# A change to a kernel

A Trainium2 kernel in Tile. Each change is traced through the code before it is run; then its result is given, and at the end why.

## The inputs

From the reference program:

~~~python
D_MODEL = 1024
BATCH = 1
SEQ = 1024
DEPTH = 1
MEM_LEN = 256
SSM_GROUP = 16
SSM_WIDTH = 768
SSM_GROUPS = SSM_WIDTH // SSM_GROUP
SSM_STATE = 64
SSM_DT_MIN = 0.001
SSM_DT_MAX = 0.1
ATT_HEAD_DIM = 64
ATT_HEADS_PER_GROUP = 4
DILATION_PATTERN = ((128, 1), (512, 4), (2048, 16))
ATT_GROUPS = len(DILATION_PATTERN)
ATT_HEADS = ATT_GROUPS * ATT_HEADS_PER_GROUP
ATT_WIDTH = ATT_HEADS * ATT_HEAD_DIM
ATT_MERGED = ATT_HEADS_PER_GROUP * ATT_HEAD_DIM
ATT_SCALE = ATT_HEAD_DIM ** -0.5
ROT_DIM = ATT_HEAD_DIM // 4
ROPE_THETA = 500000.0
XATT_HEADS = 4
XATT_HEAD_DIM = D_MODEL // XATT_HEADS
XATT_SCALE = XATT_HEAD_DIM ** -0.5
D_FF = 4 * D_MODEL
DEEPNORM_ALPHA = (2 * DEPTH) ** 0.25
DEEPNORM_BETA = (8 * DEPTH) ** -0.25
LN_EPS = 1e-5
NEG_INF = -1e30
OFF_U = 0
OFF_Q = OFF_U + SSM_WIDTH
OFF_K = OFF_Q + ATT_WIDTH
OFF_V = OFF_K + ATT_WIDTH
OFF_GS = OFF_V + ATT_WIDTH
OFF_GA = OFF_GS + D_MODEL
IN_COLS = OFF_GA + D_MODEL
~~~

The reference program's inputs, by name, type and shape:

~~~text
x: float32 [1, 1024, 1024]
mem: float32 [1, 256, 1024]
positions: int32 [1, 1024]
ln_in_g: float32 [1024]
ln_in_b: float32 [1024]
w_in: float32 [1, 1024, 5120]
b_in: float32 [1, 5120]
ssm_log_dt: float32 [1, 48]
ssm_a_re: float32 [1, 48, 64]
ssm_a_im: float32 [1, 48, 64]
ssm_b_re: float32 [1, 48, 64, 16]
ssm_b_im: float32 [1, 48, 64, 16]
ssm_c_re: float32 [1, 48, 16, 64]
ssm_c_im: float32 [1, 48, 16, 64]
ssm_d: float32 [1, 768]
w_glu: float32 [1, 768, 2048]
b_glu: float32 [1, 2048]
w_att_up: float32 [1, 256, 1024]
w_mix_out: float32 [1, 1024, 1024]
b_mix_out: float32 [1, 1024]
ln1_g: float32 [1, 1024]
ln1_b: float32 [1, 1024]
w_xq: float32 [1, 1024, 1024]
w_xkv: float32 [1, 1024, 2048]
w_xo: float32 [1, 1024, 1024]
ln2_g: float32 [1, 1024]
ln2_b: float32 [1, 1024]
w_ff1: float32 [1, 1024, 4096]
b_ff1: float32 [1, 4096]
w_ff2: float32 [1, 4096, 1024]
b_ff2: float32 [1, 1024]
ln3_g: float32 [1, 1024]
ln3_b: float32 [1, 1024]
~~~

## The kernel

This version passes the check below. Parts that the changes do not touch are left out, as marked.

~~~python
from collections import deque
from contextlib import ExitStack
import numpy as np
import concourse.bass as bass
import concourse.tile as tile
from concourse import mybir
from concourse._compat import with_exitstack
FT = mybir.dt.float32
FR = mybir.dt.float32r
I32 = mybir.dt.int32
AF = mybir.ActivationFunctionType
OP = mybir.AluOpType
AX = mybir.AxisListType
PSUM = bass.MemoryType.PSUM
DRAM = bass.MemoryType.DRAM
SEQ = 1024
D = 1024
NT = SEQ // 128
KB = D // 128
MEM = 256
G = 48
ALPHA = 2.0 ** 0.25
ATT_SCALE = 0.125
XATT_SCALE = 0.0625
LN_EPS = 1e-5
NWH = 6
NRAW = 3
MAGIC = 12582912.0
def _split_bits(v, bits, n):
    parts = []
    rest = float(v)
    for _ in range(n - 1):
        e = int(np.floor(np.log2(abs(rest))))
        q = 2.0 ** (e - bits + 1)
        p = float(np.round(rest / q) * q)
        parts.append(p)
        rest -= p
    parts.append(float(np.float32(rest)))
    return parts
HALF_PI = _split_bits(np.pi / 2, 8, 4)
LN2 = _split_bits(np.log(2.0), 12, 3)
INV_FREQ = [float(np.float32(v)) for v in (
    np.float32(500000.0) ** (-np.arange(0, 16, 2, dtype=np.float32) / np.float32(16)))]
@with_exitstack
def block_kernel(ctx, tc, I, out, dbg=None):
    nc = tc.nc
    dbg = dbg or {}
    act, dve, pool, pe, sp = nc.scalar, nc.vector, nc.gpsimd, nc.tensor, nc.sync
    ctx.enter_context(tc.manual_schedule())
    def open_pool(name, side, **kw):
        p = tc.tile_pool(name=name, bufs=1, side=side, **kw)
        return p, p.__enter__()
    def close_pool(p):
        p.__exit__(None, None, None)
    con_c, con = open_pool("con", "left")
    win_c, win = open_pool("win", "left")
    act_c, actp = open_pool("actp", "left")
    ps_c, ps = open_pool("ps", "left", space=PSUM)
    dr_c, dr = open_pool("dr", None, space=DRAM)
    cst = con.tile([128, 514], FT, name="cst")
    ident = cst[:, 0:128]
# ... lines 62 to 65 left out
    cols = con.tile([128, 70], FT, name="cols")
    dcol = con.tile([128, G], FT, name="dcol")
    hbg = con.tile([128, 16], FT, name="hbg")
    hbz = con.tile([128, 8], FT, name="hbz")
    COL_U, COL_G, COL_GLU, COL_F1 = 0, 6, 22, 38
    def mmbank(shape=(128, 512)):
        return ps.tile(list(shape), FT, name="mm", tag="mm", bufs=4)
    def axbank(shape):
        return ps.tile(list(shape), FT, name="ax", tag="ax", bufs=4)
    def mm3(o, lh, ll, rh, rl, first, last):
        pe.matmul(o, lhsT=lh, rhs=rh, start=first, stop=False)
        pe.matmul(o, lhsT=lh, rhs=rl, start=False, stop=False)
        pe.matmul(o, lhsT=ll, rhs=rh, start=False, stop=last)
    class Stream:
        def __init__(self):
            self.req = []
            self.nd = self.ns = self.nu = 0
            self.raw = {}
            self.sp = {}
        def add(self, ap, n):
            self.req.append((ap, n))
        def pump(self, limit=10 ** 9):
            while True:
                moved = False
                while self.nd < min(len(self.req), limit) and self.nd - self.ns < NRAW:
                    ap, n = self.req[self.nd]
                    t = win.tile([128, 1024], FT, name="wraw", tag="wraw", bufs=NRAW)
                    sp.dma_start(t[:, :n], ap)
                    self.raw[self.nd] = t
                    self.nd += 1
                if self.ns < self.nd and self.ns - self.nu < NWH:
                    n = self.req[self.ns][1]
                    r = self.raw.pop(self.ns)
                    h = win.tile([128, 1024], FR, name="whi", tag="whi", bufs=NWH)
                    l = win.tile([128, 1024], FR, name="wlo", tag="wlo", bufs=NWH)
                    act.copy(h[:, :n], r[:, :n])
                    dve.tensor_sub(l[:, :n], r[:, :n], h[:, :n].bitcast(FT))
                    self.sp[self.ns] = (h, l)
                    self.ns += 1
                    moved = True
                if not moved:
                    return
        def get(self, ahead=0):
            i = self.nu + ahead
            if i not in self.sp:
                self.pump()
            return self.sp[i]
        def done(self):
            self.sp.pop(self.nu)
            self.nu += 1
    W = Stream()
    a_dr = dr.tile([8, 128, 2, 512], FT, name="a_dr")
    b_dr = dr.tile([8, 128, 2, 512], FT, name="b_dr")
    u_dr = dr.tile([128, G, 128], FT, name="u_dr")
    y_dr = dr.tile([128, G, 128], FT, name="y_dr")
    h_dr = dr.tile([NT, 128, D], FT, name="h_dr")
    at_dr = dr.tile([3, SEQ, 264], FT, name="at_dr")
    g_dr = dr.tile([16, 128, SEQ], FT, name="g_dr")
    for nm, n in (("wxk", 8), ("wxv", 8), ("wu", 6), ("wxqT", 8), ("wxo", 8)):
        for i in range(n):
            W.add(I[nm][i], 1024)
    for g in range(3):
        for i in range(4):
# ... lines 129 to 143 left out
    for hc in range(8):
        for i in range(4):
            W.add(I["wff1"][4 * hc + i], 1024)
        for i in range(4):
            W.add(I["wff2"][4 * hc + i], 1024)
    stp = con
    def rstd_of(mv):
        w = stp.tile([128, 4], FT, name="rs", tag="rs", bufs=3)
        v, a, y, t = (w[:, i:i + 1] for i in range(4))
        dve.tensor_scalar(v, mv[:, 1:2], LN_EPS, None, op0=OP.add)
        dve.tensor_scalar(a.bitcast(I32), v.bitcast(I32), 1, None, op0=OP.arith_shift_right)
        dve.tensor_scalar(y.bitcast(I32), a.bitcast(I32), -1.0, float(0x5F3759DF), op0=OP.mult, op1=OP.add)
        for _ in range(3):
            dve.scalar_tensor_tensor(t, y, v, y, op0=OP.mult, op1=OP.mult)
            dve.tensor_scalar(t, t, -0.5, 1.5, op0=OP.mult, op1=OP.add)
            dve.tensor_mul(y, y, t)
        dve.scalar_tensor_tensor(t, mv[:, 0:1], -1.0, y, op0=OP.mult, op1=OP.mult)
        return y, t
    def layer_norm(x, g, b, geng=pool):
        st = stp.tile([128, 2, 6], FT, name="bst", tag="bst", bufs=3)
        mv = stp.tile([128, 2], FT, name="bmv", tag="bmv", bufs=3)
        dve.bn_stats(st[:, 0, :], x[:, 0:512])
        dve.bn_stats(st[:, 1, :], x[:, 512:1024])
        dve.bn_aggr(mv, st)
        r, nm = rstd_of(mv)
        act.activation(x, x, AF.Identity, bias=nm, scale=r)
        geng.tensor_mul(x, x, g)
        pool.tensor_add(x, x, b)
    def split_ps(hi, lo, p):
        act.copy(hi, p)
        dve.tensor_sub(lo, p, hi.bitcast(FT))
    def transpose_in(x, ah, al, t, kb0=0, nk=KB):
        for b in range(nk // 4):
            p = axbank((128, 4, 128))
            for k in range(4):
                pe.transpose(p[:, k, :], x[:, (4 * b + k) * 128:(4 * b + k + 1) * 128], ident)
            sl = (slice(None), slice(kb0 + 4 * b, kb0 + 4 * b + 4), slice(t * 128, t * 128 + 128))
            split_ps(ah[sl], al[sl], p)
    sides = []
    later = []
    def defer(n, f):
        later.append([n, f])
    def slot(tick=True):
        W.pump()
        for q in later:
            q[0] -= 1
        for q in [q for q in later if q[0] < 0]:
            later.remove(q)
            q[1]()
        if tick:
            for g in list(sides):
                if next(g, "end") == "end":
                    sides.remove(g)
    kv_c, kvp = open_pool("kv", "left")
    st_c, stl = open_pool("start", "right")
    mh = stl.tile([128, KB, MEM], FR, name="mh")
    ml = stl.tile([128, KB, MEM], FR, name="ml")
    hh = actp.tile([128, KB, SEQ], FR, name="acth", tag="acth")
    hl = actp.tile([128, KB, SEQ], FR, name="actl", tag="actl")
    xt = {}
    def load_x(t):
        xt[t] = stl.tile([128, D], FT, name="xt", tag="xt", bufs=3)
        sp.dma_start(xt[t], I["x"][t])
    xm = []
    for half in range(2):
        s = slice(4 * half, 4 * half + 4)
        xm.append(stl.tile([128, 4, MEM], FT, name="xt", tag="xt", bufs=3))
        sp.dma_start(xm[half], I["memT"][:, s])
        if half == 0:
            W.pump(1)
    for half in range(2):
        s = slice(4 * half, 4 * half + 4)
        act.copy(mh[:, s], xm[half])
        dve.tensor_sub(ml[:, s], xm[half], mh[:, s].bitcast(FT))
    W.pump(2)
    load_x(0)
    lng = stl.tile([128, D], FT, name="lng")
    lnb = stl.tile([128, D], FT, name="lnb")
    sp.dma_start(cst, I["cst"])
    W.pump(3)
    sp.dma_start(lng, I["ln_in_g"].to_broadcast([128, D]))
    sp.dma_start(lnb, I["ln_in_b"].to_broadcast([128, D]))
    W.pump(4)
    load_x(1)
    load_x(2)
    sp.dma_start(cols, I["cols"])
    sp.dma_start(dcol, I["dcol"])
    def ln_in(t):
        layer_norm(xt[t], lng, lnb)
    def ln_out(t):
        x = xt.pop(t)
        transpose_in(x, hh, hl, t)
        sp.dma_start(h_dr[t], x)
        if t + 3 < NT:
            load_x(t + 3)
    T = {}
    def make_tables(tab):
        T["rope_c"] = tab.tile([128, 24, 8], FT, name="rope_c")
        T["rope_s"] = tab.tile([128, 24, 8], FT, name="rope_s")
        T["PrR"] = tab.tile([128, G, 8], FT, name="PrR")
        T["PiR"] = tab.tile([128, G, 8], FT, name="PiR")
        T["Pr"] = tab.tile([128, G, 9], FT, name="Pr")
        T["Pi"] = tab.tile([128, G, 9], FT, name="Pi")
        T["Ebc"] = tab.tile([128, G, 16], FT, name="Ebc")
        T["Ebs"] = tab.tile([128, G, 16], FT, name="Ebs")
        T["Eac"] = tab.tile([128, G, 8], FT, name="Eac")
        T["Eas"] = tab.tile([128, G, 8], FT, name="Eas")
        T["r8"] = tab.tile([128, G], FT, name="r8")
        T["fr"] = tab.tile([128, G], FT, name="fr")
        T["fi"] = tab.tile([128, G], FT, name="fi")
        T["sfr"] = tab.tile([128, G], FT, name="sfr")
        T["sfi"] = tab.tile([128, G], FT, name="sfi")
    def ts(o, i, s1, op0, s2=None, op1=None, e=dve):
        if op1 is None:
            e.tensor_scalar(o, i, s1, None, op0=op0)
        else:
            e.tensor_scalar(o, i, s1, s2, op0=op0, op1=op1)
    def stt(o, a, s, b, op0, op1):
        dve.scalar_tensor_tensor(o, a, s, b, op0=op0, op1=op1)
    def pts(o, i, s1, op0, s2=None, op1=None, e=pool):
        ts(o, i, s1, op0, s2, op1, e)
    def mac(e, o, a, s, b, tmp):
        if e is dve:
            stt(o, a, s, b, OP.mult, OP.add)
        else:
            pts(tmp, a, s, OP.mult)
            pool.tensor_add(o, tmp, b)
    def exp_acc(e, o, x, w):
        a, k, r, p, t = w
        pts(a, x, 174.0, OP.min, -174.0, OP.max, e=e)
        pts(k, a, float(1.0 / np.log(2.0)), OP.mult, MAGIC, OP.add, e=e)
        pts(k, k, MAGIC, OP.subtract, e=e)
        mac(e, r, k, -LN2[0], a, t)
# ... lines 277 to 287 left out
        pts(p, p, 1.0, OP.add, e=e)
        yield
        pts(r, k, 0.5, OP.mult, MAGIC, OP.add, e=e)
        pts(r, r, MAGIC, OP.subtract, e=e)
        e.tensor_sub(k, k, r)
        for q in (r, k):
            pts(q, q, 127.0, OP.add, 8388608.0, OP.mult, e=e)
            e.tensor_copy(a.bitcast(I32), q)
            e.tensor_mul(p, p, a)
        e.tensor_copy(o, p)
    def sincos(e, so, co, x, w):
        k, r, q, t, h = w
        pts(k, x, float(2.0 / np.pi), OP.mult, MAGIC, OP.add, e=e)
        pts(k, k, MAGIC, OP.subtract, e=e)
        mac(e, r, k, -HALF_PI[0], x, t)
# ... lines 303 to 306 left out
        pts(t, t, MAGIC, OP.add, e=e)
        pts(t, t, MAGIC, OP.subtract, e=e)
        mac(e, k, t, -4.0, k, q)
        pts(h, k, 0.5, OP.mult, -0.25, OP.add, e=e)
        pts(h, h, MAGIC, OP.add, e=e)
        pts(h, h, MAGIC, OP.subtract, e=e)
# ... lines 313 to 328 left out
        pts(co, t, 1.0, OP.add, e=e)
# ... lines 330 to 340 left out
    def params(pp):
        bc = lambda a, n: a.rearrange("p (g o) -> p g o", o=1).to_broadcast([128, G, n])
        v = lambda a: a.rearrange("p a b -> p (a b)")
        posi = pp.tile([128, 24], I32, name="posi")
        sp.dma_start(posi, I["pos"])
        posf = pp.tile([128, 24], FT, name="posf")
        ab = pp.tile([128, 3, G], FT, name="ab")
        sp.dma_start(ab, I["ssm_a"])
        ang = pp.tile([128, 24, 8], FT, name="ang")
        w = [pp.tile([128, 8 * G], FT, name=f"scr{i}") for i in range(5)]
        wr = [pp.tile([128, 192], FT, name=f"wr{i}") for i in range(5)]
        rden = pp.tile([128, G], FT, name="rden")
        dw = pp.tile([128, G], FT, name="dw")
# ... lines 354 to 360 left out
        for _ in sincos(pool, v(T["rope_s"]), v(T["rope_c"]), v(ang), wr):
            pass
        yield
        dt = pp.tile([128, G], FT, name="dt")
        are, aim = ab[:, 1, :], ab[:, 2, :]
        yield from exp_acc(dve, dt, ab[:, 0, :], [t[:, :G] for t in w])
        mg = pp.tile([128, 2, G], FT, name="mg")
# ... lines 368 to 372 left out
        th = pp.tile([128, 8, G], FT, name="th")
        sn = pp.tile([128, 8, G], FT, name="sn")
        cn = pp.tile([128, 8, G], FT, name="cn")
# ... lines 376 to 398 left out
        n = 1
        while n < 8:
            m = min(n, 8 - n)
            a = [w[i][:, :G * m].rearrange("p (g o) -> p g o", o=m) for i in range(4)]
            br_, bi_ = (q[:, :, n:n + 1].to_broadcast([128, G, m]) for q in (T["Pr"], T["Pi"]))
            pool.tensor_mul(a[0], T["Pr"][:, :, 1:m + 1], br_)
            pool.tensor_mul(a[1], T["Pi"][:, :, 1:m + 1], bi_)
# ... lines 406 to 429 left out
    def mem_proj(nm, step):
        h_ = kvp.tile([128, 8, MEM], FR, name=nm + "h")
        l_ = kvp.tile([128, 8, MEM], FR, name=nm + "l")
        for i in range(8):
            wh, wl = W.get()
            wh, wl = (t.rearrange("p (k c) -> p k c", k=KB) for t in (wh, wl))
            p = mmbank()
            for k in range(KB):
                mm3(p[:, :MEM], wh[:, k, :], wl[:, k, :], mh[:, k, :], ml[:, k, :], k == 0, k == KB - 1)
            split_ps(h_[:, i, :], l_[:, i, :], p[:, :MEM])
            W.done()
            step(i)
            slot()
        return h_, l_
    def lnstep(base):
        def f(i):
            i += base
            if i % 3 == 0:
                ln_in(i // 3)
            elif i % 3 == 2 and i >= 5:
                ln_out((i - 5) // 3)
        return f
    kh_, kl_ = mem_proj("kh", lnstep(0))
    vh_, vl_ = mem_proj("vh", lnstep(8))
    for half in range(2):
        if half:
            close_pool(st_c)
            tab_c, tab = open_pool("tab", "right")
            make_tables(tab)
            par_c, parp = open_pool("par", "right")
            sides.append(params(parp))
        for b in range(6):
            wh, wl = W.get(0 if half else b)
            wh, wl = (t.rearrange("p (k c) -> p k c", k=KB) for t in (wh, wl))
            us = kvp.tile([128, 8, 64], FT, name="us", tag="us", bufs=2)
            p = mmbank()
            s = slice(512 * half, 512 * half + 512)
            for k in range(KB):
                mm3(p, wh[:, k, :], wl[:, k, :], hh[:, k, s], hl[:, k, s], k == 0, k == KB - 1)
            act.activation(us, p.rearrange("p (c j) -> p j c", j=8), AF.Identity,
                           bias=cols[:, COL_U + b:COL_U + b + 1], scale=1.0)
            if half:
                W.done()
            else:
                for t in {0: (4,), 1: (5,), 3: (6,), 5: (7,)}.get(b, ()):
                    ln_out(t)
                for t in {0: (6,), 2: (7,)}.get(b, ()):
                    ln_in(t)
            for g8 in range(8):
                sp.dma_start(u_dr.rearrange("(j ci) g c -> ci j g c", j=8)[:, :, 8 * b + g8, 64 * half:64 * half + 64],
                             us[16 * g8:16 * g8 + 16])
            slot()
    def abst():
        return kvp.tile([128, 512], FT, name="abst", tag="us", bufs=2)
    for cb in range(8):
        wh, wl = W.get()
        wh, wl = (t.rearrange("p (k c) -> p k c", k=KB) for t in (wh, wl))
        for ch in range(2):
# ... lines 488 to 494 left out
            ab = abst()
            act.copy(ab, p)
            sp.dma_start(a_dr[4 * ch + cb // 2, :, cb % 2, :], ab)
        W.done()
        slot()
    for c in range(2):
        for h in range(4):
            wh, wl = W.get()
            wh, wl = (t.rearrange("p (k c) -> p k c", k=2) for t in (wh, wl))
            for kh in range(2):
                p = mmbank()
                for k in range(2):
                    s = (slice(None), 2 * h + k, slice(kh * 128, kh * 128 + 128))
                    mm3(p, vh_[s], vl_[s], wh[:, k, :], wl[:, k, :], k == 0, k == 1)
                ab = abst()
                act.copy(ab, p)
                sp.dma_start(b_dr[4 * c + h, :, kh, :], ab)
            W.done()
            slot()
    while sides:
        slot()
    ts(hbg, cols[:, COL_G:COL_G + 16], 0.5, OP.mult)
    ts(hbz, cols[:, COL_GLU + 8:COL_GLU + 16], 0.5, OP.mult)
# ... lines 518 to 520 left out
    xe = ssm.tile([128, 4, 9, 16], FT, name="xe")
    cmx = [ssm.tile([128, 4, 10, 16], FT, name=f"cmx{i}") for i in range(2)]
    dts = ssm.tile([128, 4, 128], FT, name="dts")
    pool.memset(xe, 0.0)
    pool.memset(dts, 0.0)
    for t in cmx:
        pool.memset(t, 0.0)
    tt = lambda o, a, b, op: pool.tensor_tensor(o, a, b, op=op)
    def ssm_tables(b, d):
        gs = slice(4 * b, 4 * b + 4)
        raw = ssm.tile([128, 4, 4, 16], FT, name="sraw", tag="sraw", bufs=1)
        sp.dma_start(raw, I["ssm_bc"][b])
        U = ssm.tile([128, 4, 128], FT, name="U", tag="U", bufs=2)
        sp.dma_start(U, u_dr[:, gs, :])
        d["U"] = U
        f16 = lambda a: a[:, gs].rearrange("p (g o) -> p g o", o=1).to_broadcast([128, 4, 16])
        w = ssm.tile([128, 4, 4, 16], FT, name="sw", tag="sw", bufs=1)
        big = ssm.tile([128, 640], FT, name="sbig", tag="sbig", bufs=1)
# ... lines 539 to 549 left out
        bm = ssm.tile([128, 4, 8, 16], FT, name="bm", tag="bm", bufs=1)
# ... lines 551 to 568 left out
        ec = ssm.tile([128, 4, 8, 16], FT, name="ec", tag="ec", bufs=1)
        es = ssm.tile([128, 4, 8, 16], FT, name="es", tag="es", bufs=1)
# ... lines 571 to 580 left out
    def ssm_pe1(d):
# ... lines 582 to 584 left out
        bt = ssm.tile([128, 4, 128], FT, name="bt", tag="bt", bufs=1)
# ... lines 586 to 596 left out
    def ssm_pe2(b, d):
# ... lines 598 to 600 left out
        vd = ssm.tile([128, 4, 128], FT, name="vd", tag="vd", bufs=1)
        t2 = ssm.tile([128, 4, 128], FT, name="t2", tag="t2", bufs=1)
# ... lines 603 to 607 left out
        gt = ssm.tile([128, 4, 128], FT, name="gt", tag="gt", bufs=1)
# ... lines 609 to 611 left out
        t3 = ssm.tile([128, 4, 128], FT, name="t3", tag="t2", bufs=1)
# ... lines 613 to 617 left out
    def ssm_pe3(b, d):
        p = axbank((128, 4, 128))
        yo = ssm.tile([128, 4, 128], FT, name="yo", tag="vd", bufs=1)
        for g in range(4):
            pe.matmul(p[:, g, :], lhsT=dts[:, g, :], rhs=d["U"][:, g, :], start=True, stop=False)
            pe.matmul(p[:, g, 1:128], lhsT=d["cm"][:, g, 2:10, :].rearrange("p j o -> p (j o)"),
                      rhs=d["H"][:, g, 0:127], start=False, stop=True)
        for g in range(4):
            stt(yo[:, g, :], d["U"][:, g, :], dcol[:, 4 * b + g:4 * b + g + 1], p[:, g, :], OP.mult, OP.add)
        sp.dma_start(y_dr[:, 4 * b:4 * b + 4, :], yo)
    def ssm_side():
        ds = [dict() for _ in range(13)]
        for _ in ssm_tables(0, ds[0]):
            pass
        for _ in range(3):
            yield
        for b in range(12):
            ssm_pe1(ds[b])
            yield
            ssm_pe2(b, ds[b])
            if b < 11:
                for _ in ssm_tables(b + 1, ds[b + 1]):
                    pass
            yield
            yield
            ssm_pe3(b, ds[b])
            ds[b].clear()
            yield
    att_c, att = open_pool("att", "right")
    def tok(g, n):
        if g == 0:
            return 128 * n, 1, n > 0
        if g == 1:
            return n // 2 + 512 * (n % 2), 4, n % 2 > 0
        return n, 8, False
    class Tile_:
        pass
    def qkv_tile(g, n, bias):
        o = Tile_()
        o.g, o.n = g, n
        off, step, o.prev = tok(g, n)
        o.off, o.step = off, step
        sl = slice(off, off + 127 * step + 1, step)
        ws = [[t.rearrange("p (k c) -> p k c", k=2) for t in W.get(i)] for i in range(4)]
        wv = [[t.rearrange("p (k c) -> p k c", k=4) for t in W.get(4 + i)] for i in range(2)]
        last = n == 7
        p = mmbank()
        for k in range(KB):
            w = ws[k // 2]
            mm3(p, hh[:, k, sl], hl[:, k, sl], w[0][:, k % 2, :], w[1][:, k % 2, :], k == 0, k == KB - 1)
            if last and k % 2:
                W.done()
                W.pump()
        qk = att.tile([128, 8, 64], FT, name="qk", tag="qk", bufs=1)
        o.qk = qk
        dve.tensor_add(qk.rearrange("p h d -> p (h d)"), p, bias[:, 0:512])
        rt = att.tile([128, 2, 8, 2, 8], FT, name="rt", tag="rt", bufs=1)
        cb = T["rope_c"][:, 8 * g + n, :][:, None, None, :].to_broadcast([128, 8, 2, 8])
        sb = T["rope_s"][:, 8 * g + n, :][:, None, None, :].to_broadcast([128, 8, 2, 8])
        xr = qk[:, :, 0:16].rearrange("p h (a d) -> p h a d", a=2)
        dve.tensor_mul(rt[:, 0], xr, cb)
        dve.tensor_mul(rt[:, 1], xr, sb)
        dve.tensor_sub(xr[:, :, 0, :], rt[:, 0, :, 0, :], rt[:, 1, :, 1, :])
        dve.tensor_add(xr[:, :, 1, :], rt[:, 0, :, 1, :], rt[:, 1, :, 0, :])
        yield o
        p = mmbank()
        for k in range(KB):
            w = wv[k // 4]
            mm3(p[:, :256], hh[:, k, sl], hl[:, k, sl], w[0][:, k % 4, :], w[1][:, k % 4, :], k == 0, k == KB - 1)
            if last and k % 4 == 3:
                W.done()
                W.pump()
        o.v = att.tile([128, 256], FT, name="v", tag="v", bufs=4)
        dve.tensor_add(o.v, p[:, :256], bias[:, 512:768])
    def att_T(o):
        p = axbank((128, 4, 128))
        q = o.qk.rearrange("p (a h) d -> p a (h d)", a=4)
        for a in range(4):
            pe.transpose(p[:, a, :], q[:, a, :], ident)
        o.qkT = att.tile([128, 4, 128], FT, name="qkT", tag="qkT", bufs=3)
        act.copy(o.qkT, p)
    def att_S(o, pv):
        lo = 0 if o.prev else 128
        o.st = att.tile([128, 264], FT, name="st", tag="st", bufs=2)
        o.P = att.tile([128, 4, 256], FT, name="P", tag="P", bufs=1)
        nm = att.tile([128, 4], FT, name="nm", tag="nm", bufs=2)
        p = [axbank((128, 2, 256)) for _ in range(2)]
        for b in range(2):
            for a in range(0 if o.prev else 1, 2):
                for h2 in range(2):
                    r = slice(64 * h2, 64 * h2 + 64)
                    k = (o if a else pv).qkT
                    pe.matmul(p[h2][:, b, 128 * a:128 * a + 128], lhsT=o.qkT[r, b, :], rhs=k[r, 2 + b, :],
                              start=True, stop=True)
        for h in range(4):
            mk = mask_par if o.g == 2 else mask_band[:, lo:256]
            dve.tensor_tensor_reduce(out=o.P[:, h, lo:256], in0=p[h % 2][:, h // 2, lo:256], in1=mk, scale=1.0,
                                     scalar=-3e38, op0=OP.add, op1=OP.max, accum_out=o.st[:, 260 + h:261 + h])
        dve.tensor_scalar(nm, o.st[:, 260:264], -ATT_SCALE, None, op0=OP.mult)
        for h in range(4):
            act.activation(o.P[:, h, lo:256], o.P[:, h, lo:256], AF.Exp, bias=nm[:, h:h + 1], scale=ATT_SCALE,
                           accum_out=o.st[:, 256 + h:257 + h])
    def att_PT(o):
        lo = 0 if o.prev else 1
        o.PT = att.tile([128, 4, 2, 128], FT, name="PT", tag="PT", bufs=1)
        for b in range(2):
            p = axbank((128, 2, 2, 128))
            for h2 in range(2):
                for a in range(lo, 2):
                    pe.transpose(p[:, h2, a, :], o.P[:, 2 * b + h2, a * 128:a * 128 + 128], ident)
            eng = act.copy if b else dve.tensor_copy
            eng(o.PT[:, 2 * b:2 * b + 2, lo:2, :], p[:, :, lo:2, :])
    def att_PV(o, pv):
        p = axbank((128, 256))
        for h in range(4):
            hs = slice(64 * h, 64 * h + 64)
            if o.prev:
                pe.matmul(p[:, hs], lhsT=o.PT[:, h, 0, :], rhs=pv.v[:, hs], start=True, stop=False)
            pe.matmul(p[:, hs], lhsT=o.PT[:, h, 1, :], rhs=o.v[:, hs], start=not o.prev, stop=True)
        act.copy(o.st[:, 0:256], p)
        sp.dma_start(at_dr[o.g, o.off:o.off + 127 * o.step + 1:o.step, :], o.st)
    prevs = {}
    pend = deque()
    def att_flush(n):
        while len(pend) > n:
            pend.popleft()()
    sides.append(ssm_side())
    hist = []
    for g in range(3):
        bias = att.tile([128, 768], FT, name="bq", tag="bq", bufs=1)
        sp.dma_start(bias, I["b_qkv"][g:g + 1, :].to_broadcast([128, 768]))
        for n in range(8):
            gen = qkv_tile(g, n, bias)
            o = next(gen)
            hist.append(o)
            i = len(hist) - 1
            if i >= 3:
                att_PV(hist[i - 3], hist[i - 4] if i >= 4 else None)
            if i >= 2:
                att_PT(hist[i - 2])
            slot()
            next(gen, None)
            if i >= 1:
                att_S(hist[i - 1], hist[i - 2] if i >= 2 else None)
            att_T(o)
            slot()
    def att_tail():
        i = len(hist)
        for e in range(3):
            att_PV(hist[i - 3 + e], hist[i - 4 + e])
            if e < 2:
                att_PT(hist[i - 2 + e])
            if e < 1:
                att_S(hist[i - 1], hist[i - 2])
            yield
    g_tail = att_tail()
    sides.insert(0, g_tail)
    state = {"att": att_c, "ssm": ssm_c}
    def merge_side():
        yf_c, yf = open_pool("yf", "left")
        state["yf"] = yf_c
        ath = yf.tile([128, 2, SEQ], FR, name="ath")
        atl = yf.tile([128, 2, SEQ], FR, name="atl")
        yh = yf.tile([128, 6, SEQ], FR, name="yh")
        yl = yf.tile([128, 6, SEQ], FR, name="yl")
        state.update(ath=ath, atl=atl, yh=yh, yl=yl)
        def load(t):
            a = mg_p.tile([128, 3, 264], FT, name="am", tag="am", bufs=3)
            sp.dma_start(a, at_dr[:, 128 * t:128 * t + 128, :].rearrange("g p f -> p g f"))
            return a
        mg_c, mg_p = open_pool("mg", "right")
        state["mg"] = mg_c
        nxt = load(0)
        que = deque()
        def m_tail(t, a):
            p = axbank((128, 2, 128))
            for k in range(2):
                pe.transpose(p[:, k, :], a[:, 0, 128 * k:128 * k + 128], ident)
            s = slice(128 * t, 128 * t + 128)
            split_ps(ath[:, :, s], atl[:, :, s], p)
        for t in range(NT):
            a = nxt
            w = mg_p.tile([128, 32], FT, name="mw", tag="mw", bufs=2)
# ... lines 801 to 803 left out
            dve.tensor_max(M, M, a[:, 2, 260:264])
            dve.tensor_sub(dd, a[:, :, 260:264], M[:, None, :].to_broadcast([128, 3, 4]))
            act.activation(e, dd, AF.Exp, scale=ATT_SCALE)
            dve.tensor_mul(dd, e, a[:, :, 256:260])
            dve.tensor_add(den, dd[:, 0, :], dd[:, 1, :])
# ... lines 809 to 822 left out
        def y_a(i):
            b, jh = divmod(i, 2)
            y = mg_p.tile([128, 4, 128], FT, name="yb", tag="am", bufs=3)
            for g8 in range(8):
                sp.dma_start(y[16 * g8:16 * g8 + 16],
                             y_dr.rearrange("(j ci) g c -> ci j g c", j=8)[:, 4 * jh:4 * jh + 4, 8 * b + g8, :])
            return y
        def y_b(y):
            v = mg_p.tile([128, 4, 128], FT, name="yv", tag="yv", bufs=1)
            pool.tensor_mul(v, y, y)
            pool.tensor_scalar(v, v, 0.044715, 1.0, op0=OP.mult, op1=OP.add)
            pool.tensor_mul(v, v, y)
            return v
        def y_c(i, y, v):
            b, jh = divmod(i, 2)
            js = slice(4 * jh, 4 * jh + 4)
            act.activation(v, v, AF.Tanh, scale=float(np.sqrt(2.0 / np.pi)))
            dve.scalar_tensor_tensor(v, v, 1.0, y, op0=OP.add, op1=OP.mult)
            vp = v.rearrange("p j c -> p c j")
            yhb, ylb = (q[:, b, :].rearrange("p (c j) -> p c j", j=8)[:, :, js] for q in (yh, yl))
            act.activation(yhb, vp, AF.Copy, scale=0.5)
            dve.scalar_tensor_tensor(ylb, vp, 0.5, yhb.bitcast(FT), op0=OP.mult, op1=OP.subtract)
# ... lines 845 to 855 left out
    def launch_merge():
        if merged[0] or sides:
            return
        close_pool(state["att"])
        close_pool(state["ssm"])
        close_pool(tab_c)
        g = merge_side()
        sides.append(g)
        merged[0] = True
    sg_c, sgp = open_pool("sgp", "left")
    for b in range(16):
        wh, wl = W.get()
        wh, wl = (t.rearrange("p (k c) -> p k c", k=KB) for t in (wh, wl))
        for half in range(2):
# ... lines 870 to 873 left out
            sg = sgp.tile([128, 512], FT, name="sg", tag="sg", bufs=2)
# ... lines 875 to 889 left out
    xh = actp.tile([128, KB, SEQ], FR, name="acth", tag="acth")
    xl = actp.tile([128, KB, SEQ], FR, name="actl", tag="actl")
    for m in range(8):
        gl = {}
        for j in range(2):
            for half in range(2):
                gl[j, half] = mx.tile([128, 512], FT, name="gl", tag=f"gl{j}", bufs=1 if j else 2)
# ... lines 897 to 900 left out
        for half in range(2):
# ... lines 902 to 905 left out
            sb[half] = mx.tile([128, 512], FT, name="sb", tag="sb", bufs=2)
            act.activation(sb[half], p, AF.Tanh, bias=hbz[:, m:m + 1], scale=0.5)
            pool.tensor_scalar(sb[half], sb[half], 0.5, 0.5, op0=OP.mult, op1=OP.add)
        W.done()
        slot()
        wz = [t.rearrange("p (k c) -> p k c", k=KB) for t in W.get()]
        for half in range(2):
            p = mmbank()
# ... lines 914 to 918 left out
        W.done()
        slot()
        wz = [t.rearrange("p (k c) -> p k c", k=KB) for t in W.get()]
        for half in range(2):
            g2 = mx.tile([128, 512], FT, name="gl", tag="gl1", bufs=1)
# ... lines 924 to 929 left out
            dve.tensor_add(g2, g2, sb[half])
            act.copy(xh[:, m, s], g2)
            dve.tensor_sub(xl[:, m, s], g2, xh[:, m, s].bitcast(FT))
        W.done()
        slot()
    close_pool(mx_c)
    close_pool(state["yf"])
    nat_c, nat = open_pool("nat", "left")
    hn = nat.tile([128, NT, D], FT, name="hn")
    def nat_gemm(ah, al, evac):
        for c in range(2):
            for t in range(NT):
                ws = [[w.rearrange("p (k c) -> p k c", k=2) for w in W.get(i)] for i in range(4)]
                p = mmbank()
                sl = slice(128 * t, 128 * t + 128)
                for k in range(KB):
                    w = ws[k // 2]
                    mm3(p, ah[:, k, sl], al[:, k, sl], w[0][:, k % 2, :], w[1][:, k % 2, :], k == 0, k == KB - 1)
                    if t == NT - 1 and k % 2:
                        W.done()
                        W.pump()
                evac(c, t, p)
                slot()
    rows_c, rows = open_pool("rows", "right")
    def load_rows(*names):
        r = []
        for i, n in enumerate(names):
            t = rows.tile([128, D], FT, name=f"row{i}", tag=f"row{i}", bufs=1)
            sp.dma_start(t, I[n].to_broadcast([128, D]))
            r.append(t)
        return r
    for t in range(NT):
        sp.dma_start(hn[:, t, :], h_dr[t])
    g1, b1, bm_ = load_rows("ln1_g", "ln1_b", "b_mix")
    pool.tensor_scalar(bm_, bm_, 1.0 / ALPHA, None, op0=OP.mult)
    for t in range(NT):
        pool.tensor_add(hn[:, t, :], hn[:, t, :], bm_)
    def evac_mix(c, t, p):
        cs = slice(512 * c, 512 * c + 512)
        dve.scalar_tensor_tensor(hn[:, t, cs], hn[:, t, cs], ALPHA, p, op0=OP.mult, op1=OP.add)
        if c == 1:
            layer_norm(hn[:, t, :], g1, b1, dve)
            defer(3, lambda: transpose_in(hn[:, t, :], xh, xl, t))
    nat_gemm(xh, xl, evac_mix)
    ptp_c, ptp = open_pool("ptp", "right")
    ph = ptp.tile([128, 4, SEQ], FR, name="ph")
    pl = ptp.tile([128, 4, SEQ], FR, name="pl")
    def evac_xs(c, t, p):
        pp = rows.tile([128, 512], FT, name="pp", tag=f"row{(8 * c + t) % 3}", bufs=1)
        pv = p.rearrange("p (h m) -> p h m", h=2)
        w = stp.tile([128, 8], FT, name="xw", tag="xw", bufs=2)
        dve.reduce_max(w[:, 0:2], pv, axis=AX.X)
        dve.tensor_scalar(w[:, 2:4], w[:, 0:2], -XATT_SCALE, None, op0=OP.mult)
        for h in range(2):
            act.activation(pp[:, 256 * h:256 * h + 256], pv[:, h, :], AF.Exp, bias=w[:, 2 + h:3 + h], scale=XATT_SCALE,
                           accum_out=w[:, 4 + h:5 + h])
        dve.reciprocal(w[:, 6:8], w[:, 4:6])
        for h in range(2):
            dve.tensor_scalar(pp[:, 256 * h:256 * h + 256], pp[:, 256 * h:256 * h + 256], w[:, 6 + h:7 + h], None,
                              op0=OP.mult)
        if c == 0:
            defer(2, lambda: transpose_in(pp, ph, pl, t, 0, 4))
        else:
            defer(2, lambda: transpose_in(pp, xh, xl, t, 0, 4))
    nat_gemm(xh, xl, evac_xs)
    class Cat:
        def __init__(self, a, b):
            self.a, self.b = a, b
        def __getitem__(self, s):
            p, k, c = s
            return self.a[p, k, c] if k < 4 else self.b[p, k - 4, c]
    g2_, b2_, bf2 = load_rows("ln2_g", "ln2_b", "b_ff2")
    def tail_xo(t):
        transpose_in(hn[:, t, :], xh, xl, t)
        defer(5, lambda: dve.scalar_tensor_tensor(hn[:, t, :], hn[:, t, :], ALPHA, bf2, op0=OP.mult, op1=OP.add))
    def evac_xo(c, t, p):
        cs = slice(512 * c, 512 * c + 512)
        dve.scalar_tensor_tensor(hn[:, t, cs], hn[:, t, cs], ALPHA, p, op0=OP.mult, op1=OP.add)
        if c == 1:
            layer_norm(hn[:, t, :], g2_, b2_, dve)
            defer(3, lambda: tail_xo(t))
    nat_gemm(Cat(ph, xh), Cat(pl, xl), evac_xo)
    fh, fl = ph, pl
    for hc in range(8):
        if hc == 7:
            g3, b3 = load_rows("ln3_g", "ln3_b")
        for half in range(2):
            s = slice(512 * half, 512 * half + 512)
            for i in range(4):
                w = [t.rearrange("p (k c) -> p k c", k=KB) for t in W.get(0 if half else i)]
                p = mmbank()
                for k in range(KB):
                    mm3(p, w[0][:, k, :], w[1][:, k, :], xh[:, k, s], xl[:, k, s], k == 0, k == KB - 1)
                r = sgp.tile([128, 512], FT, name="sg", tag="sg", bufs=2)
                j = COL_F1 + 4 * hc + i
                act.activation(r, p, AF.Relu, bias=cols[:, j:j + 1], scale=1.0)
                pool.tensor_mul(r, r, r)
                act.copy(fh[:, i, s], r)
                dve.tensor_sub(fl[:, i, s], r, fh[:, i, s].bitcast(FT))
                if half:
                    W.done()
                slot()
        last = hc == 7
        for c, t in [(c, t) for t in range(NT) for c in range(2)] if last else [(c, t) for c in range(2) for t in range(NT)]:
            cs = slice(512 * c, 512 * c + 512)
            p = mmbank()
            sl = slice(128 * t, 128 * t + 128)
            ws = [[w.rearrange("p (k c) -> p k c", k=2) for w in W.get(2 * c * last + i)] for i in range(2)]
            for k in range(4):
                w = ws[k // 2]
                mm3(p, fh[:, k, sl], fl[:, k, sl], w[0][:, k % 2, :], w[1][:, k % 2, :], k == 0, k == 3)
                if t == NT - 1 and k % 2 and not last:
                    W.done()
                    W.pump()
            dve.tensor_add(hn[:, t, cs], hn[:, t, cs], p)
            if last and c == 1:
                layer_norm(hn[:, t, :], g3, b3, dve)
                sp.dma_start(out[128 * t:128 * t + 128, :], hn[:, t, :])
            slot()
    close_pool(ptp_c)
    close_pool(rows_c)
    close_pool(nat_c)
    close_pool(sg_c)
    close_pool(act_c)
    close_pool(win_c)
    close_pool(con_c)
    close_pool(ps_c)
    close_pool(dr_c)
def _layout(inputs):
    A = {k: np.asarray(v) for k, v in inputs.items()}
    f = np.float32
    c = np.ascontiguousarray
    def colblk(w):
        k, n = w.shape
        return c(w.reshape(k // 128, 128, n // 128, 128).transpose(2, 1, 0, 3).reshape(n // 128, 128, k))
    def natblk(w):
        k, n = w.shape
        return c(w.reshape(k // 256, 2, 128, n // 512, 512).transpose(3, 0, 2, 1, 4).reshape(-1, 128, 1024))
    w_in, b_in = A["w_in"][0], A["b_in"][0]
    o = {}
    o["x"] = c(A["x"].reshape(NT, 128, D))
    o["memT"] = c(A["mem"][0].T.reshape(KB, 128, MEM).transpose(1, 0, 2))
    pos = A["positions"][0]
    p = np.arange(128)
# ... lines 1074 to 1081 left out
    U, Q, K_, V, GS = 0, 768, 1536, 2304, 3072
    o["cols"] = c(np.concatenate([b_in[U:Q].reshape(6, 128), b_in[GS:].reshape(16, 128),
                                  A["b_glu"][0].reshape(16, 128), A["b_ff1"][0].reshape(32, 128)], 0).T)
    o["dcol"] = c(np.tile(A["ssm_d"][0].reshape(G, 16).T, (8, 1)))
    o["b_qkv"] = c(np.stack([np.concatenate([b_in[s + 256 * g:s + 256 * g + 256] for s in (Q, K_, V)])
                             for g in range(3)]))
    o["wxk"], o["wxv"] = colblk(A["w_xkv"][0][:, :D]), colblk(A["w_xkv"][0][:, D:])
# ... lines 1089 to 1101 left out
    o["wff2"] = c(np.concatenate([natblk(w2[512 * i:512 * i + 512]) for i in range(8)]))
    dup = lambda a: np.concatenate([a, a], 0)
    o["ssm_a"] = c(np.stack([np.broadcast_to(A["ssm_log_dt"][0], (128, G)), dup(A["ssm_a_re"][0].T),
                             dup(A["ssm_a_im"][0].T)], 1))
    br, bi = (A[k][0].transpose(1, 0, 2) for k in ("ssm_b_re", "ssm_b_im"))
    cr, ci = (A[k][0].transpose(2, 0, 1) for k in ("ssm_c_re", "ssm_c_im"))
    cat = lambda a, b: np.concatenate([a, b], 0)
    bc = np.stack([cat(br, bi), cat(bi, br), cat(cr, ci), cat(ci, cr)], 1)
    o["ssm_bc"] = c(bc.reshape(128, 4, 12, 4, 16).transpose(2, 0, 1, 3, 4))
# ... lines 1111 to 1120 left out
def kernel(**inputs):
    import concourse.bacc as _bacc
    from concourse.bass_utils import run_bass_kernel_spmd as _run
    nc = _bacc.Bacc("TRN2", target_bir_lowering=False, num_devices=1)
    arrays = {f"in_{k}_dram": a for k, a in _layout(inputs).items()}
    I = {k[3:-5]: nc.dram_tensor(k, a.shape, mybir.dt.from_np(a.dtype), kind="ExternalInput").ap()
         for k, a in arrays.items()}
    out = nc.dram_tensor("out_0_dram", (SEQ, D), FT, kind="ExternalOutput").ap()
    with tile.TileContext(nc) as tc:
        block_kernel(tc, I, out)
    r = _run(nc, [arrays], core_ids=[0])
    return r.results[0]["out_0_dram"].reshape(1, SEQ, D)
~~~

## The check

Each version is built for the chip and then run in the instruction-level simulator with its race detector on. The run must end, and the outputs must be finite and agree with the reference within bounds. A version can fail by a data race, a semaphore race, a deadlock, NaN or inf, wrong values, a read of memory that it has not written, or a refusal by the build. The simulator fills memory that was never written with NaN and refuses most reads of bytes that still belong to an earlier tile. Tile gives a tile its slot at its first write; tiles of one tag take their slots in the order in which the code first writes them, while other ready work may be reordered; a deadlock over slots is found when the kernel is built.

## Change 1, to the kernel above

~~~diff
--- before.py
+++ after.py
@@ -24,7 +24,7 @@
 XATT_SCALE = 0.0625
 LN_EPS = 1e-5
 NWH = 6
-NRAW = 3
+NSTART = 38
 MAGIC = 12582912.0
 def _split_bits(v, bits, n):
     parts = []
@@ -87,9 +87,12 @@
         def pump(self, limit=10 ** 9):
             while True:
                 moved = False
-                while self.nd < min(len(self.req), limit) and self.nd - self.ns < NRAW:
+                while self.nd < min(len(self.req), limit) and self.nd - self.ns < (3 if self.nd < NSTART else 2):
                     ap, n = self.req[self.nd]
-                    t = win.tile([128, 1024], FT, name="wraw", tag="wraw", bufs=NRAW)
+                    if self.nd < NSTART and self.nd % 3 == 2:
+                        t = kvp.tile([128, 1024], FT, name="wrx", tag="wrx", bufs=1)
+                    else:
+                        t = win.tile([128, 1024], FT, name="wraw", tag="wraw", bufs=2)
                     sp.dma_start(t[:, :n], ap)
                     self.raw[self.nd] = t
                     self.nd += 1
@@ -147,28 +150,31 @@
         for i in range(4):
             W.add(I["wff2"][4 * hc + i], 1024)
     stp = con
-    def rstd_of(mv):
-        w = stp.tile([128, 4], FT, name="rs", tag="rs", bufs=3)
-        v, a, y, t = (w[:, i:i + 1] for i in range(4))
-        dve.tensor_scalar(v, mv[:, 1:2], LN_EPS, None, op0=OP.add)
-        dve.tensor_scalar(a.bitcast(I32), v.bitcast(I32), 1, None, op0=OP.arith_shift_right)
-        dve.tensor_scalar(y.bitcast(I32), a.bitcast(I32), -1.0, float(0x5F3759DF), op0=OP.mult, op1=OP.add)
-        for _ in range(3):
-            dve.scalar_tensor_tensor(t, y, v, y, op0=OP.mult, op1=OP.mult)
-            dve.tensor_scalar(t, t, -0.5, 1.5, op0=OP.mult, op1=OP.add)
-            dve.tensor_mul(y, y, t)
-        dve.scalar_tensor_tensor(t, mv[:, 0:1], -1.0, y, op0=OP.mult, op1=OP.mult)
-        return y, t
-    def layer_norm(x, g, b, geng=pool):
-        st = stp.tile([128, 2, 6], FT, name="bst", tag="bst", bufs=3)
-        mv = stp.tile([128, 2], FT, name="bmv", tag="bmv", bufs=3)
-        dve.bn_stats(st[:, 0, :], x[:, 0:512])
-        dve.bn_stats(st[:, 1, :], x[:, 512:1024])
-        dve.bn_aggr(mv, st)
-        r, nm = rstd_of(mv)
-        act.activation(x, x, AF.Identity, bias=nm, scale=r)
-        geng.tensor_mul(x, x, g)
-        pool.tensor_add(x, x, b)
+    def ln_norm(xs):
+        n = len(xs)
+        st = stp.tile([128, 2, 2, 6], FT, name="bst", tag="bst", bufs=2)
+        mv = stp.tile([128, 2, 2], FT, name="bmv", tag="bmv", bufs=2)
+        w = stp.tile([128, 4, 2], FT, name="rs", tag="rs", bufs=2)
+        for i, x in enumerate(xs):
+            for j in range(2):
+                dve.bn_stats(st[:, i, j, :], x[:, 512 * j:512 * j + 512])
+        for i in range(n):
+            dve.bn_aggr(mv[:, i, :], st[:, i])
+        v, z, t, r = (w[:, i, :n] for i in range(4))
+        dve.tensor_scalar(v, mv[:, :n, 1], LN_EPS, None, op0=OP.add)
+        dve.tensor_scalar(z.bitcast(I32), v.bitcast(I32), -0.5, float(0x5F3759DF), op0=OP.mult, op1=OP.add)
+        for c in (3.0, 12.0, 768.0):
+            dve.tensor_mul(t, z, z)
+            dve.tensor_mul(t, t, v)
+            dve.scalar_tensor_tensor(z, t, -c, z, op0=OP.add, op1=OP.mult)
+        dve.tensor_scalar(r, z, -1.0 / 8192, None, op0=OP.mult)
+        dve.scalar_tensor_tensor(t, z, 1.0 / 8192, mv[:, :n, 0], op0=OP.mult, op1=OP.mult)
+        for i, x in enumerate(xs):
+            act.activation(x, x, AF.Identity, bias=w[:, 2, i:i + 1], scale=w[:, 3, i:i + 1])
+    def ln_affine(xs, g, b, geng):
+        for x in xs:
+            geng.tensor_mul(x, x, g)
+            pool.tensor_add(x, x, b)
     def split_ps(hi, lo, p):
         act.copy(hi, p)
         dve.tensor_sub(lo, p, hi.bitcast(FT))
@@ -202,12 +208,12 @@
     hl = actp.tile([128, KB, SEQ], FR, name="actl", tag="actl")
     xt = {}
     def load_x(t):
-        xt[t] = stl.tile([128, D], FT, name="xt", tag="xt", bufs=3)
+        xt[t] = stl.tile([128, D], FT, name="xt", tag="xt", bufs=4)
         sp.dma_start(xt[t], I["x"][t])
     xm = []
     for half in range(2):
         s = slice(4 * half, 4 * half + 4)
-        xm.append(stl.tile([128, 4, MEM], FT, name="xt", tag="xt", bufs=3))
+        xm.append(stl.tile([128, 4, MEM], FT, name="xt", tag="xt", bufs=4))
         sp.dma_start(xm[half], I["memT"][:, s])
         if half == 0:
             W.pump(1)
@@ -217,6 +223,7 @@
         dve.tensor_sub(ml[:, s], xm[half], mh[:, s].bitcast(FT))
     W.pump(2)
     load_x(0)
+    load_x(1)
     lng = stl.tile([128, D], FT, name="lng")
     lnb = stl.tile([128, D], FT, name="lnb")
     sp.dma_start(cst, I["cst"])
@@ -224,19 +231,24 @@
     sp.dma_start(lng, I["ln_in_g"].to_broadcast([128, D]))
     sp.dma_start(lnb, I["ln_in_b"].to_broadcast([128, D]))
     W.pump(4)
-    load_x(1)
     load_x(2)
+    load_x(3)
     sp.dma_start(cols, I["cols"])
     sp.dma_start(dcol, I["dcol"])
-    def ln_in(t):
-        layer_norm(xt[t], lng, lnb)
+    def ln_in(q):
+        xs = [xt[2 * q], xt[2 * q + 1]]
+        ln_norm(xs)
+        ln_affine(xs, lng, lnb, pool)
     def ln_out(t):
         x = xt.pop(t)
         transpose_in(x, hh, hl, t)
         sp.dma_start(h_dr[t], x)
-        if t + 3 < NT:
-            load_x(t + 3)
+        if t + 4 < NT:
+            load_x(t + 4)
     T = {}
+    def load_bq(g):
+        T["bq", g] = tab.tile([128, 768], FT, name="bq", tag="bq", bufs=2)
+        sp.dma_start(T["bq", g], I["b_qkv"][g:g + 1, :].to_broadcast([128, 768]))
     def make_tables(tab):
         T["rope_c"] = tab.tile([128, 24, 8], FT, name="rope_c")
         T["rope_s"] = tab.tile([128, 24, 8], FT, name="rope_s")
@@ -441,13 +453,14 @@
             step(i)
             slot()
         return h_, l_
+    LN_IN = {1: 0, 7: 1}
+    LN_OUT = {7: 0, 8: 1, 14: 2, 15: 3}
     def lnstep(base):
         def f(i):
-            i += base
-            if i % 3 == 0:
-                ln_in(i // 3)
-            elif i % 3 == 2 and i >= 5:
-                ln_out((i - 5) // 3)
+            if base + i in LN_IN:
+                ln_in(LN_IN[base + i])
+            if base + i in LN_OUT:
+                ln_out(LN_OUT[base + i])
         return f
     kh_, kl_ = mem_proj("kh", lnstep(0))
     vh_, vl_ = mem_proj("vh", lnstep(8))
@@ -456,6 +469,8 @@
             close_pool(st_c)
             tab_c, tab = open_pool("tab", "right")
             make_tables(tab)
+            load_bq(0)
+            load_bq(1)
             par_c, parp = open_pool("par", "right")
             sides.append(params(parp))
         for b in range(6):
@@ -471,10 +486,10 @@
             if half:
                 W.done()
             else:
-                for t in {0: (4,), 1: (5,), 3: (6,), 5: (7,)}.get(b, ()):
+                if b in (0, 2):
+                    ln_in(2 + b // 2)
+                for t in {3: (4, 5), 5: (6, 7)}.get(b, ()):
                     ln_out(t)
-                for t in {0: (6,), 2: (7,)}.get(b, ()):
-                    ln_in(t)
             for g8 in range(8):
                 sp.dma_start(u_dr.rearrange("(j ci) g c -> ci j g c", j=8)[:, :, 8 * b + g8, 64 * half:64 * half + 64],
                              us[16 * g8:16 * g8 + 16])
@@ -744,8 +759,9 @@
     sides.append(ssm_side())
     hist = []
     for g in range(3):
-        bias = att.tile([128, 768], FT, name="bq", tag="bq", bufs=1)
-        sp.dma_start(bias, I["b_qkv"][g:g + 1, :].to_broadcast([128, 768]))
+        bias = T["bq", g]
+        if g == 1:
+            load_bq(2)
         for n in range(8):
             gen = qkv_tile(g, n, bias)
             o = next(gen)
@@ -961,15 +977,22 @@
     for t in range(NT):
         sp.dma_start(hn[:, t, :], h_dr[t])
     g1, b1, bm_ = load_rows("ln1_g", "ln1_b", "b_mix")
-    pool.tensor_scalar(bm_, bm_, 1.0 / ALPHA, None, op0=OP.mult)
-    for t in range(NT):
-        pool.tensor_add(hn[:, t, :], hn[:, t, :], bm_)
+    def ln_pair(t, g, b, tail, n0, n1):
+        xs = [hn[:, t - 1, :], hn[:, t, :]]
+        def first():
+            ln_norm(xs)
+            defer(1, lambda: ln_affine(xs, g, b, dve))
+        def last():
+            tail(t - 1)
+            tail(t)
+        defer(n0, first)
+        defer(n1, last)
     def evac_mix(c, t, p):
         cs = slice(512 * c, 512 * c + 512)
         dve.scalar_tensor_tensor(hn[:, t, cs], hn[:, t, cs], ALPHA, p, op0=OP.mult, op1=OP.add)
-        if c == 1:
-            layer_norm(hn[:, t, :], g1, b1, dve)
-            defer(3, lambda: transpose_in(hn[:, t, :], xh, xl, t))
+        pool.tensor_add(hn[:, t, cs], hn[:, t, cs], bm_[:, cs])
+        if c == 1 and t % 2:
+            ln_pair(t, g1, b1, lambda u: transpose_in(hn[:, u, :], xh, xl, u), 1, 5)
     nat_gemm(xh, xl, evac_mix)
     ptp_c, ptp = open_pool("ptp", "right")
     ph = ptp.tile([128, 4, SEQ], FR, name="ph")
@@ -1005,9 +1028,8 @@
     def evac_xo(c, t, p):
         cs = slice(512 * c, 512 * c + 512)
         dve.scalar_tensor_tensor(hn[:, t, cs], hn[:, t, cs], ALPHA, p, op0=OP.mult, op1=OP.add)
-        if c == 1:
-            layer_norm(hn[:, t, :], g2_, b2_, dve)
-            defer(3, lambda: tail_xo(t))
+        if c == 1 and t % 2:
+            ln_pair(t, g2_, b2_, tail_xo, 0, 4)
     nat_gemm(Cat(ph, xh), Cat(pl, xl), evac_xo)
     fh, fl = ph, pl
     for hc in range(8):
@@ -1042,10 +1064,18 @@
                     W.done()
                     W.pump()
             dve.tensor_add(hn[:, t, cs], hn[:, t, cs], p)
-            if last and c == 1:
-                layer_norm(hn[:, t, :], g3, b3, dve)
-                sp.dma_start(out[128 * t:128 * t + 128, :], hn[:, t, :])
+            if last and c == 1 and (t % 2 or t == 6):
+                ts_ = [t] if t >= 6 else [t - 1, t]
+                xs = [hn[:, u, :] for u in ts_]
+                ln_norm(xs)
+                def fin(ts_=ts_, xs=xs):
+                    ln_affine(xs, g3, b3, dve)
+                    for u, x in zip(ts_, xs):
+                        sp.dma_start(out[128 * u:128 * u + 128, :], x)
+                defer(1, fin)
             slot()
+    while later:
+        slot()
     close_pool(ptp_c)
     close_pool(rows_c)
     close_pool(nat_c)
~~~

### Trace

1. The hunks in order.
 - `NRAW` goes and `NSTART = 38` comes. `pump` allows 3 raw tiles ahead below 38 and 2 after. Every third raw tile below 38 uses tag `wrx` in `kvp` (bufs 1); the others use `wraw` (bufs 2).
 - `rstd_of` and `layer_norm` become `ln_norm` (pairs) and `ln_affine`, with tags `bst`, `bmv`, `rs` at bufs 2.
 - `xt` goes to bufs 4 and loads are reordered; `ln_in` takes pairs; `load_bq` puts `bq` in `tab`, bufs 2.
 - `LN_IN`/`LN_OUT` schedules, the half-0 schedule and the attention bias are changed.
 - `bm_` is added in `evac_mix`; `ln_pair` defers; the final LN is paired, with a drain loop.

2. Does `self.nd < NSTART` stay inside the life of `kvp`? The requests are 8+8+6+8+8 = 38, indices 0 to 37, the last `wxo`. Request 37 is consumed in the `c`/`h` loop that reads `vh_`, while `kvp` is open. The first pump call is `W.pump(1)`, after `kv_c, kvp = open_pool("kv", "left")`. `kvp` is a closure variable assigned before that call, so the name resolves. The `wrx` indices are 2, 5, ..., 35, and all are split before use 37. The close of kv is in the omitted lines, but no `wrx` tile is made or read after that loop.

3. Can the raw slots deadlock? For nd below 38, at most 3 are outstanding, which are consecutive indices. Any three consecutive indices hold exactly one with residue 2 and two others, so 1 `wrx` and 2 `wraw` suffice. Tile nd waits for tile nd-3 of its class. With nd = 5, `wrx` needs index 2 split; nd-ns<3 means ns>=3, so it is already issued. For nd = 6, the `wraw` slots hold indices 3 and 4, and ns>=4 means index 3 has been split. At the border, nd = 38 needs ns>=37; `wraw` may hold 36 and 37, and 36 is split. At nd = 39, ns>=38 and 37 is split. Index 35 is `wrx`. No wait lies behind its own release.

4. Early pumps: `W.pump(1)` loads 0 and splits it, and moved is True, so it loops. `W.pump(2)`, `(3)` and `(4)` each do likewise. Index 2 goes to `wrx`. The DMAs on `sp` are in order and their slot waits are already satisfied.

5. `xt` with bufs 4: xm0, xm1, x0, x1 fill four. x2 waits for xm0's readers `act.copy` and `dve.tensor_sub`, written before it in code; x3 waits for xm1's. Both are [128,1024] in FT. x4 is loaded in `ln_out(0)`, after `transpose_in` and the store of x0. The store to `h_dr` precedes the load on `sp`, and its completion frees the slot.

6. LN schedule: `ln_in(0)` at step 1, `ln_in(1)` at step 7. `ln_out(0)` at 7 and `ln_out(1)` at 8, after `ln_in(0)`. `ln_out(2)` is at 14 and `ln_out(3)` at 15. `mem_proj` "vh" has base 8, so keys 8, 14 and 15 fall there. At half 0, b = 0: `ln_in(2)` needs xt[4], xt[5], loaded in `ln_out(0)`, `ln_out(1)`. At b = 2, `ln_in(3)` needs xt[6], xt[7], loaded in `ln_out(2)`, `(3)`. b = 3 outputs 4, 5; b = 5 outputs 6, 7.

7. Which `hh` columns does half 0 read? `s` = 0 to 512, tokens of tiles 0 to 3, all written by `ln_out(3)` at step 15, before b = 0. Half 1 reads 512 to 1024, tiles 4 to 7, written by b = 5 of half 0. The old schedule wrote tile 3 at i = 14, so the order is equivalent. `ident` is used at step 7, after `cst` is loaded.

8. Order within one step: at i = 7 `ln_in(1)` runs, then `ln_out(0)`. `ln_in(1)` puts activation on ACT waiting for x2, x3 statistics; these are loaded. `transpose_in(x0)` needs pool's affine for pair 0, issued at step 1. No cycle.

9. Does `ln_norm` compute rstd? The tile `w` is [128,4,2]; v = w[:,0,:n], z = w[:,1,:n], t = w[:,2,:n], r = w[:,3,:n]. The z seed: `z.bits = -0.5*bits(v) + 0x5F3759DF`. v's int32 is converted to fp32 (rounded to 24 bits) and the result converted back to int. The old code used the same arithmetic class after a shift. v about 1 has bits 0x3F800000; half is 0x1FC00000; the difference is 0x3F7759DF, about 0.966. Rounding moves it by some 64 units, harmless. v is positive.

10. The iterations: with y, Newton is y' = y(1.5 - 0.5 v y²) = -0.5 y (v y² - 3). The code sets z1 = (v z0² - 3) z0 = -2 y1. Then v z1² = 4 v y1², and (4 v y1² - 12) z1 = 4(v y1² - 3)(-2 y1) = -8 y1 (v y1² - 3) = 16 y2. Then v z2² = 256 v y2², minus 768 = 256(v y2² - 3), times 16 y2 gives 4096 y2 (v y2² - 3) = -8192 y3. The constants 3, 12 and 768 agree. `r = z * (-1/8192) = y3`. `t = z * (1/8192) * mean = -y3*mean`, the needed bias. Signs are right.

11. Operand check: `stt(z, t, -c, z, add, mult)` is (t - c)*z. In-place elementwise use on equal patterns is safe. `mv[:, :n, 1]` is [128,n] with step 2, matching v. `scalar_tensor_tensor(t, z, imm, mv[:, :n, 0], mult, mult)` has no in-place input. `bn_aggr(mv[:, i, :], st[:, i])`: st[:, i] is [128,2,6], the old form. `bias=w[:,2,i:i+1]` and `scale=w[:,3,i:i+1]` are [128,1]. For n = 1 the unused halves are not read. Bit-view dtypes follow the old y line, though the input is now v directly.

12. Do three buffers down to two lose anything? Each set is consumed by the activations of its own pair, all issued inside `ln_norm`; the next pair but one waits for these. Nothing deferred reads `w`: `ln_affine` reads only x, g and b.

13. `load_bq` refers to `tab`, which is assigned in `block_kernel` at half 1; the closure sees it. The calls come after that. `bq` 0 and 1 are loaded before par opens. The third, at g = 1, reuses the slot of bq 0. Its last reader is `next(gen, None)` at g = 0, n = 7, issued before. `bias = T["bq", g]` at g = 2 finds its key. `tab` closes in `launch_merge`, which returns without closing it until sides are empty. The printed closes are after attention in code.

14. Space: `con` changes from 3*(64+...) to 2*(96+...) bytes, if tiles are padded about the same. `win` loses one 4 KiB slot. `kvp` gains 4 KiB during the start, `stl` gains 4 KiB. `tab` gains 6 KiB while `att` loses 3 KiB. Net at start: win -4, kv +4, xt +4, so +4 KiB. Start phase in KiB: cst 2.0, cols/dcol/hb about 0.6, win 2*4+12*4 = 56, act 64, kv 4*8 = 32, wrx 4, us 2*2 = 4, right side mh, ml 16, xt 16, lng, lnb 8. The sum is about 203 plus small tiles. In bytes: win 57344, act 65536, kv 32768+4096+4096 = 40960, start 16384+16384+8192 = 40960, giving 204800. con: 2056+280+192+64+32 = 2624, plus bst 192, bmv 32, rs 64, and xw 2*32, about 2976, plus padding. The total is 207776 against about 208 KiB. It fits, with some 5 KB left if other con tiles are small; the omitted lines 62 to 65 appear to slice `cst`.

15. Half-1 phase: tab has rope 2*768, PrR/PiR 2*1536, Pr/Pi 2*1728, Ebc/Ebs 2*3072, Eac/Eas 2*1536, five of 192, giving 18240, and bq 6144: 24384. par: scr 5*1536, wr 5*768, ang 768, th/sn/cn 3*1536, others under 2 KB: about 19 KB, partly hidden. Together about 43.5 KB against the start pool's 40960. Left is 57344+65536+40960+2976 = 166816; about 212,800 less 166816 is about 46,000 bytes. Printed par: posi 96, posf 96, ab 576, ang 768, scr 7680, wr 3840, rden 192, dw 192, dt 192, mg 384, th, sn, cn 4608: 18624. With tab 24384 that is 43008, leaving about 3,000 for any hidden tiles. Per-tile padding to 32 bytes adds little. The old layout had 6144 more there. The attention phase: tab +6144, att -3072, win -4096, so net less.

16. Deferred work in `evac_mix`. The sum: before, hn held h + b_mix/ALPHA, then ALPHA*hn + p. Now ALPHA*h + p + b_mix. Equal, and the scaling of `bm_` is gone. `bm_[:, cs]` is read by pool up to c = 1, t = 7, before `evac_xs` reuses `row2` in code order.
 - `ln_pair` at t = 7: defer 1, then `first`, then `ln_affine` deferred 1, `last` deferred 5. After evac of t = 7, the slot decrements 1→0; the next slot gives -1 and runs first. These fall in `nat_gemm(xh, xl, evac_xs)`.

17. Does that next GEMM read `xh` before it is transposed? In evac_xs, c = 0, t = 6 reads xh columns of tile 6. Slot after mix t = 7: last n1 5→4. evac_xs slots: t0 3, t1 2, t2 1, t3 0, t4 -1, so it runs before t = 5's matmuls. Good for 6 and 7. Pair (4,5) was set at t = 5: slots t5 4, t6 3, t7 2, xs t0 1, t1 0, t2 -1, before t = 3. Pair (2,3): at t3 4, t4, t5, t6, t7 = 0, xs t0 -1, run after t0's matmuls and before t1. Pair (0,1): before xs. Every tile precedes its reader.
 - But transposes write `xh` while mix still reads it: c = 1, t later reads columns t only; tiles 0, 1 are finished. Fine.

18. Affine before transposes, and rows: g1, b1 live in row0, row1. `evac_xs` makes `pp` with tag row{(8c+t)%3}: t = 0 takes row0, whose holder g1 is still to be read by deferred `ln_affine` for pair (6,7). When? The slot after mix t7: first 1→0. The slot after xs t0: -1, runs `first`, which appends affine with 1. The slot after t1: 0; after t2: -1, affine runs. However pp for t = 0 is allocated and written in evac_xs(0), with tag `row0`, before that. Its first write is `act.activation(pp...)` at xs t = 0, issued before `ln_affine` reads g1. Is the decrement earlier? In `slot`, `for q in later: q[0] -= 1` runs first; n = 1 becomes 0 after mix t7, and only q[0] < 0 runs. So `first` runs in the slot after xs t0, and its affine later still.

19. The slot question then: pp's first write wants row0, bufs 1, held by g1. g1's last accessor, `ln_affine`'s `geng.tensor_mul(x, x, g)` for tiles 6 and 7, comes later in program order. The release of g1 depends on all its accessors, so pp waits for an instruction behind it. Under `tc.manual_schedule()` the order is the code's. The ACT activation writing pp waits for the DVE multiply, and that multiply waits for `act.activation(x, x, AF.Identity...)` issued later on ACT behind it. That is a cycle on ACT. If the slot were handed over anyway, the read of g1 would hit another tile's bytes. Recheck with the old code: `layer_norm` ran immediately in evac_mix, so g1 and b1 were done before pp; only transposes were deferred.

20. The same in evac_xo: `g2_`, `b2_` are replaced at hc = 7 by ln3 rows, long after; the 0 and 4 defers end early in hc = 0. `tail_xo` for pair (6,7) runs after five slots, and half 0 of ff1 reads xh columns 0 to 511, tiles 0 to 3, done by then; half 1 starts after 4 slots. Slot after xo t7: 4→3, then i0 2, i1 1, i2 0, i3 -1, before half 1. Clean. The bf2 add by `defer(5)` precedes the first hn add, as its slots end at six more, near half 1.

21. Final LN: `fin` binds its defaults and the drain loop empties `later` before pools close. `W.pump` with nothing left returns. Clean.

22. Weighing: the fault in steps 18 and 19 is certain on every schedule, since under `tc.manual_schedule()` the code's order keeps pp's write on ACT ahead of the `AF.Identity` activations that g1's last read needs. Because slots are given at first write and released after all accessors, the build should find the cycle over tag `row0`; a stale read would be the alternative. The tight space sum in step 15 is secondary. Forecast: a deadlock over slots at build.

Verdict before the run: it deadlocks (chance of passing: 4 in 100).

### Result

The version deadlocked.

~~~text
DeadlockException: Deadlock detected!
Tile pp_9045 (needed by I-9049, InstActivation from kernel.py::1007) is waiting for a slot of tag 'row0' of pool 'rows' (bufs=1); all of that tag's slots are held by row0_8421.
Tile wraw_9420 (needed by I-9421, InstDMACopy from kernel.py::96) is waiting for a slot of tag 'wraw' (without tag= or offset=, a tile's tag is its name) of pool 'win' (bufs=2); all of that tag's slots are held by wraw_8999, wraw_9011.
If the tiles on a line above must be live at the same time, raise bufs= for their tag or give some of them another tag.
  line 1159, in kernel: with tile.TileContext(nc) as tc:
~~~

## Trying a fix

Steps 18 and 19 found this: `pp_9045`, written by I-9049, is the first `pp`, and `row0_8421` is `g1`. `wraw_9420` is a follower, its slots freed behind it on ACT. Pair (4,5) affines late too. The idle `sg` slots can carry two `pp` tiles.

~~~diff
--- before.py
+++ after.py
@@ -999,5 +999,8 @@
     pl = ptp.tile([128, 4, SEQ], FR, name="pl")
     def evac_xs(c, t, p):
-        pp = rows.tile([128, 512], FT, name="pp", tag=f"row{(8 * c + t) % 3}", bufs=1)
+        if c == 0 and t < 2:
+            pp = sgp.tile([128, 512], FT, name="pp", tag="sg", bufs=2)
+        else:
+            pp = rows.tile([128, 512], FT, name="pp", tag=f"row{(8 * c + t) % 3}", bufs=1)
         pv = p.rearrange("p (h m) -> p h m", h=2)
         w = stp.tile([128, 8], FT, name="xw", tag="xw", bufs=2)
~~~

The last affine is issued in the slot after t = 2, so `pp` first takes `row0` at t = 3 and `row1` at t = 4, behind every read of `g1` and `b1`. At t = 2 it takes `row2`, whose `bm_` is finished. The `sg` tiles are transposed before ff1 needs them, and no space is added. The remaining risk is a fault hidden behind the build stop, such as a value fault or a race. Chance of passing: 88 in 100.

The patched version passed the check.

The run confirms that the order over `row0` was the fault and that the build now ends; the outputs agree, though the patched version was not run on a chip. It cures the fault: the first two `pp` tiles use slots that stand idle then, and `row2` follows. All of the change is kept, with no pool enlarged, and no other printed place needs mending. Its hunks passed together, so none is proven alone.

## Why change 1 failed

A slot with `bufs=1` is free only after the last use of its holder, and, by the check's section, tiles of one tag take their slots at first write in the code's order. A first write placed ahead of that use deadlocks when the use also waits behind it on an engine whose order is fixed, as `tc.manual_schedule()` fixes it here. Before the change, `layer_norm` ran at once in `evac_mix`, so `g1` and `b1` were done before the first `pp`. After it, the activation that writes the first `pp` stands on ACT ahead of the `AF.Identity` activations of tiles 6 and 7, whose results the last reads of `g1` need.

On a chip. The build stops while the instructions are being ordered, so no program exists and nothing reaches a chip.

The trace in hindsight. The forecast was right. Steps 18 and 19 decided it, by counting the deferred slots against pp's first write.

Step 20 is false in "The bf2 add by `defer(5)` precedes the first hn add". For tiles 6 and 7, `tail_xo` runs in the slot after i = 3 of half 0. Six slots on is the slot after c = 0, t = 1 of the second product, behind the hn adds of tiles 0 and 1. It does precede the adds of tiles 6 and 7 themselves.

Steps 14 and 15 rested partly on left-out lines. The patched version keeps those pools and passed, so their space, together with the `wrx`, `bq` and `ln_norm` changes, holds in the simulator.

To carry over. When a change defers the reads of a tile, count the slots to the last deferred read. Where a later tile of the same tag needs that slot and is first written ahead of that read, check that the read does not in turn wait, directly or through other engines, for work queued behind that write. Under `tc.manual_schedule()` such an order deadlocks; without that wait the write only waits for the slot.
